# A change to a kernel

A Trainium2 kernel in raw Bass. Each change is traced through the code before it is run; then its result is given, and at the end why.

## The inputs

From the reference program:

~~~python
D_MODEL = 1024
BATCH = 1
SEQ = 512
DEPTH = 2
MEM_LEN = 256
EPS = 1e-6
N_EVEN = (DEPTH + 1) // 2
N_ODD = DEPTH // 2
HEAD_DIM = 64
SWA_Q_HEADS = (D_MODEL // 2) // HEAD_DIM
SWA_KV_HEADS = SWA_Q_HEADS // 4
WINDOW = 128
SWA_Q_COLS = SWA_Q_HEADS * HEAD_DIM
SWA_KV_COLS = SWA_KV_HEADS * HEAD_DIM
SWA_COLS = SWA_Q_COLS + 2 * SWA_KV_COLS
RWKV_HEADS = (D_MODEL // 2) // HEAD_DIM
RWKV_WIDTH = RWKV_HEADS * HEAD_DIM
RWKV_DECAY_RANK = 64
RWKV_A_RANK = 64
RWKV_GATE_RANK = 128
RWKV_COLS = 3 * RWKV_WIDTH + RWKV_DECAY_RANK + RWKV_A_RANK + RWKV_GATE_RANK
RWKV_LN_EPS = 64e-5
EVEN_IN_COLS = SWA_COLS + RWKV_COLS
EVEN_MIX_WIDTH = SWA_Q_COLS + RWKV_WIDTH
GLA_HEADS = 4
GLA_KEY_WIDTH = D_MODEL // 2
GLA_VAL_WIDTH = D_MODEL
GLA_DK = GLA_KEY_WIDTH // GLA_HEADS
GLA_DV = GLA_VAL_WIDTH // GLA_HEADS
GLA_GATE_RANK = 16
GLA_GATE_NORM = 16.0
GLA_CHUNK = 64
ODD_IN_COLS = 2 * GLA_KEY_WIDTH + 2 * GLA_VAL_WIDTH + GLA_GATE_RANK
XA_HEADS = 4
XA_HEAD_DIM = 128
~~~

The reference program's inputs, by name, type and shape:

~~~text
x: float32 [1, 512, 1024]
mem: float32 [1, 256, 1024]
norm_mix: float32 [2, 1024]
norm_xattn: float32 [2, 1024]
norm_moe: float32 [2, 1024]
norm_final: float32 [1024]
ev_w_in: float32 [1, 1024, 2560]
ev_sinks: float32 [1, 8]
ev_mu: float32 [1, 1792]
ev_w0: float32 [1, 512]
ev_w2: float32 [1, 64, 512]
ev_a0: float32 [1, 512]
ev_a2: float32 [1, 64, 512]
ev_g2: float32 [1, 128, 512]
ev_k_k: float32 [1, 512]
ev_k_a: float32 [1, 512]
ev_r_k: float32 [1, 8, 64]
ev_lnx_w: float32 [1, 512]
ev_lnx_b: float32 [1, 512]
ev_w_out: float32 [1, 1024, 1024]
od_w_in: float32 [1, 1024, 3088]
od_gate_up: float32 [1, 16, 512]
od_gate_b: float32 [1, 512]
od_onorm: float32 [1, 256]
od_w_out: float32 [1, 1024, 1024]
mem_norm: float32 [1024]
mem_wk: float32 [1024, 512]
mem_wv: float32 [1024, 512]
xa_wq: float32 [2, 1024, 512]
xa_wo: float32 [2, 512, 1024]
moe_w_group: float32 [2, 1024, 4]
moe_b_group: float32 [2, 4]
moe_w_expert: float32 [2, 1024, 32]
moe_b_expert: float32 [2, 32]
moe_w1: float32 [2, 32, 1024, 512]
moe_w3: float32 [2, 32, 1024, 512]
moe_w2: float32 [2, 32, 512, 1024]
~~~

## The kernel

This version passes the check below. Parts that the changes do not touch are left out, as marked.

~~~python
from contextlib import ExitStack
import concourse.bass as bass
from concourse import mybir
from concourse.alu_op_type import AluOpType as ALU
F32 = mybir.dt.float32
I32 = mybir.dt.int32
U32 = mybir.dt.uint32
ACT = mybir.ActivationFunctionType
AX = mybir.AxisListType
P = 128
SEQ, D, MEM = 512, 1024, 256
KD = D // P
# ... lines 13 to 15 left out
CH = 128
# ... lines 17 to 40 left out
LOADS = [("ev_kvx", 0), ("ev_q", 2), ("ev_k", 1), ("ev_r", 2), ("ev_v", 0), ("ev_o0", 1), ("ev_o1", 0),
# ... lines 42 to 61 left out
def use_of(name):
    slot, loaded, former = dict(LOADS)[name], 0, None
# ... lines 64 to 89 left out
def trunk(nc, a, hrows, out):
    with ExitStack() as ctx:
# ... lines 92 to 103 left out
        HT = sb("HT", [P, KD, SEQ])
        RING = cursor[0]
        W = [sb(f"W{i}", [P, 4096]) for i in range(6)]
        W8 = [w[:, :].rearrange("p (k n) -> p k n", k=8) for w in W]
        W4 = [w[:, :].rearrange("p (k n) -> p k n", k=4) for w in W]
        WORK = cursor[0]
        cursor[0] += 72 * KB
        ident = sb("ident", [P, P])
        ones = sb("ones", [P, P])
        pair = sb("pair", [P, P])
        tri = sb("tri", [P, 2, P])
# ... lines 115 to 123 left out
        def col(name, k):
            c = PARAMS[name][0] + k
            return par[:, c:c + 1]
# ... lines 127 to 184 left out
        gq = sb("gq", [P, 4, SEQ], at=WORK)
        gk = sb("gk", [P, 4, SEQ], at=WORK + 8 * KB)
        gv = sb("gv", [P, TT, D], at=WORK + 16 * KB)
        gl = sb("gl", [P, 4, SEQ], at=WORK + 32 * KB)
        og = sb("og", [P, KD, SEQ], at=WORK + 40 * KB)
# ... lines 190 to 196 left out
        gsq = sb("gsq", [P, KD, CH], at=S3)
        grs = sb("grs", [P, 4, CH], at=S3 + 4 * KB)
        gsn = sb("gsn", [P, 4, 256], at=S3 + 24 * KB)
        gkt = sb("gkt", [P, 512], at=S3 + 44 * KB)
        gat = sb("gat", [P, 4, CH], at=S3 + 46 * KB)
# ... lines 202 to 271 left out
        ps = ctx.enter_context(nc.psum_tensor("ps", [P, 8, 512], F32))
        s = {n: ctx.enter_context(nc.semaphore(n)) for n in (
            "v_step", "a_step", "g_step",
            "ident_in", "consts", "par_in", "par_turned", "par_ready", "x_in", "x_turned", "lora_in",
            "xt_ready", "sq_ready", "sq_added", "sum_ready", "rstd_ready", "h_ready", "proj_done", "proj_taken", "res_done",
            "sm_scored", "sm_max", "sm_exp", "sm_norm", "sm_turned", "sm_pt", "sm_pv", "sm_out",
            "shifted", "lora_done", "lora_taken", "kk_max", "pre_a", "pre_p", "post_v", "post_a", "post_p", "gate_done", "gate_in", "bonus_sum", "bonus_p", "bonus_in", "half_done", "half_in",
            "ck_scan", "ck_mid", "ck_cs", "ck_rh", "ck_sn", "ck_exp", "ck_el", "ck_vc", "ck_turned", "ck_tok", "ck_mat", "ck_masked", "ck_kmat", "ck_kraw", "ck_kmask", "ck_sd", "ck_y", "ck_y_in", "ck_s",
            "iv_tl", "iv_tr", "iv_u", "iv_ul", "iv_v", "iv_x", "akv_done", "akv_in", "wt_done", "wt_in", "u_done", "u_in",
            "g_cs", "g_exp", "g_scaled", "g_turned", "g_tok", "g_mat", "g_masked", "g_y", "g_sq", "g_sum", "g_ln", "g_rs",
            "g_added", "g_state", "g_half", "g_out",
            "mem_in", "mem_turned", "gup_in",
            "hh_half", "wr_in", "plan_v", "plan_a", "plan_p", "plan_g", "first_in", "slots_in", "h_turned", "h_taken", "h_stored",
            "xg_turned", "xgT_in", "hh_done", "hs_in", "hs_turned", "sl_in", "act_in", "y_done", "y_in",
            "xg_in", "spread_in", "added", "add_in", "gb_step", "go",
            "f_turned", "f_taken", "out_stored")}
        w_loaded = [ctx.enter_context(nc.semaphore(f"w_loaded{i}")) for i in range(3)]
        wa_in, w13_in, w2_in = ([ctx.enter_context(nc.semaphore(f"{n}{b}")) for b in range(2)] for n in ("wa_in", "w13_in", "w2_in"))
        block = ctx.enter_context(nc.Block())
        @block.sync
        def _(sp):
            sources = {
                "ev_kvx": [(W8[0][:, :, 0:256], a["ev_w_in"][0][:, 512:768]), (W8[0][:, :, 256:512], a["ev_w_in"][0][:, 2304:2560])],
                "ev_r": [(W8[2], a["ev_w_in"][0][:, 768:1280])],
                "ev_k": [(W8[1], a["ev_w_in"][0][:, 1280:1792])],
                "ev_v": [(W8[0], a["ev_w_in"][0][:, 1792:2304])],
                "xk": [(W8[2], a["mem_wk"])], "xv": [(W8[0], a["mem_wv"])],
                "xq0": [(W8[1], a["xa_wq"][0])], "xq1": [(W8[0], a["xa_wq"][1])],
                "xo0": [(W4[2], a["xa_wo"][0])], "xo1": [(W4[1], a["xa_wo"][1])],
                "od_q": [(W8[0], a["od_w_in"][0][:, 0:512])], "od_k": [(W8[1], a["od_w_in"][0][:, 512:1024])],
                "od_v0": [(W8[2], a["od_w_in"][0][:, 1024:1536])], "od_v1": [(W8[0], a["od_w_in"][0][:, 1536:2048])],
                "od_gd": [(W8[1][:, :, 0:16], a["od_w_in"][0][:, 2048:2064])],
                "od_og0": [(W8[2], a["od_w_in"][0][:, 2064:2576])], "od_og1": [(W8[0], a["od_w_in"][0][:, 2576:3088])],
                "od_o0": [(W8[1], a["od_w_out"][0][:, 0:512])], "od_o1": [(W8[2], a["od_w_out"][0][:, 512:1024])],
            }
            sources["ev_q"] = [(W8[2].rearrange("p k (j g d) -> p k j g d", j=4, g=2)[:, k, :, g, :],
                                a["ev_w_in"][0][k * P:k * P + P, 256 * g:256 * g + 256].rearrange("p (j d) -> p j d", j=4))
                               for k in range(KD) for g in range(2)]
            for h, name in enumerate(("ev_o0", "ev_o1")):
                w = a["ev_w_out"][0][:, 512 * h:512 * h + 512]
                dst = W8[dict(LOADS)[name]]
# ... lines 313 to 315 left out
            def load(name):
                slot, _, former = use_of(name)
                if former:
                    sp.wait_ge(s[former[0]], former[1])
                for dst, src in sources[name]:
                    if len(dst.shape) == 3 and len(src.shape) == 2:
                        src = src.rearrange("(k p) n -> p k n", p=P)
                    sp.dma_start(dst, src).then_inc(w_loaded[slot], 16)
            def up_half(L, b, e, half):
                k4 = slice(4 * half, 4 * half + 4)
                w1, w3 = (a[k][L][e][0].rearrange("(p k) n -> p k n", p=P) for k in ("moe_w1", "moe_w3"))
                sp.dma_start(W8[EXPERT[b]][:, k4, :], w1[:, k4, :]).then_inc((wa_in, w13_in)[half][b], 16)
                sp.dma_start(W8[EXPERT[b] + 1][:, k4, :], w3[:, k4, :]).then_inc((wa_in, w13_in)[half][b], 16)
# ... lines 329 to 386 left out
        def _(pool):
# ... lines 388 to 421 left out
            def even():
                def from_middle(c, t, CS=CS, Dp=Dp):
                    pool.wait_ge(s["ck_scan"], c + 1)
                    pool.sem_inc(s["go"], 1)
                    g.tensor_tensor(CS[:, :, :], CS[:, :, :], mid.unsqueeze(2).broadcast_to([P, 4, CH]), ALU.subtract).then_inc(s["ck_mid"], 1)
# ... lines 427 to 433 left out
                def mask_keys(c, i):
# ... lines 435 to 437 left out
                    g.tensor_tensor(part, part, tri[:, :, :].rearrange("p x t -> p (x t)").unsqueeze(1).broadcast_to([P, 2, 2 * CH]),
                                    ALU.mult).then_inc(s["ck_kmask"], 1)
                def mask_level(c, l):
                    pool.wait_ge(s["iv_u"], c * (2 * LEVELS - 2) + 2 * (l - 1))
                    g.tensor_tensor(TL[1][:, :, :], MA[c % 2][:, :, 1, 0, :],
                                    level[:, l, :].unsqueeze(1).broadcast_to([P, 4, CH]), ALU.mult).then_inc(s["iv_tr"], 1)
# ... lines 444 to 480 left out
                        st.then(ins)
                ins.then_inc(s["sq_added"], 1)
            def odd():
                for c in range(NCH):
                    y = HT[:, :, c * CH:c * CH + CH]
                    yh = y.rearrange("p (h u) t -> p h u t", u=2)
                    pool.wait_ge(s["g_rs"], c + 1)
                    g.tensor_tensor(yh, yh, grs[:, :, :].unsqueeze(2).broadcast_to([P, 4, 2, CH]), ALU.mult).then_inc(s["g_half"], 1)
                    pool.wait_ge(s["g_half"], c + 1)
                    g.tensor_tensor(y, y, og[:, :, c * CH:c * CH + CH], ALU.mult).then_inc(s["g_out"], 1)
            def moe(L, pairs):
                pool.wait_ge(s["h_ready"], 8 * (4 + 3 * L))
                st.then(g.iota(io[:, :], pattern=[[1, SEQ]], base=0, channel_multiplier=0, allow_small_or_imprecise_dtypes=True))
                st.then(g.iota(io64[:, :], pattern=[[64, 8]], base=0, channel_multiplier=0, allow_small_or_imprecise_dtypes=True))
                g.iota(tokid[:, :], pattern=[[P, TT]], base=1, channel_multiplier=1,
                       allow_small_or_imprecise_dtypes=True).then_inc(s["plan_g"], 1)
                def gather(column):
                    st2.then(g.tensor_copy(idc[:, :], column))
# ... lines 499 to 530 left out
        def _(act):
            st = Steps(act, s["a_step"])
            sc = nc.scalar
            n = {"proj": 0, "norm": 0, "xt": 8}
# ... lines 535 to 550 left out
            def norm(src, squares, width, early=False):
# ... lines 552 to 559 left out
                inverse_root(rs[:, 0:width], ps[:, 7, 0:width], D, 0).then_inc(s["rstd_ready"], 1)
            def inverse_root(dst, src, count, eps, sem=None, value=None):
                ins = sc.activation(dst, src, ACT.Ln, bias=cst[:, eps:eps + 1], scale=1.0 / count)
                if sem is None:
                    st.then(ins)
                else:
                    ins.then_inc(sem, 1)
                    act.wait_ge(sem, value)
                return sc.activation(dst, dst, ACT.Exp, scale=-0.5)
            def take(dst, src=None, last=True, func=ACT.Copy, **k):
                act.wait_ge(s["proj_done"], n["proj"] + 1)
                if src is None:
                    src = ps[:, n["proj"] % 2, :]
                ins = sc.activation(dst, src, func, **k)
                if last:
                    ins.then_inc(s["proj_taken"], 1)
                    n["proj"] += 1
            def even():
# ... lines 578 to 584 left out
                def swa_pt(b):
                    act.wait_ge(s["sm_turned"], b + 1)
                    sc.activation(spT[:, :].rearrange("p (b n) -> p b n", b=4), ps[:, 4:8, :], ACT.Copy).then_inc(s["sm_pt"], 1)
                def swa_out(b):
                    act.wait_ge(s["sm_pv"], b + 1)
                    sc.activation(SO[:, :, b * P:b * P + P], ps[:, 2, :].rearrange("p (j q) -> p j q", j=4), ACT.Copy).then_inc(s["sm_out"], 1)
# ... lines 591 to 597 left out
                def lora_tile(i):
                    j, r = i // 2, i % 2
                    act.wait_ge(s["lora_done"], i + 1)
                    sc.activation((SGt, At)[r][:, j, :], ps[:, LORA_BANK[i], :], ACT.Sigmoid,
                                  bias=col("ev_w0", 4 * r + j)).then_inc(s["lora_taken"], 1)
                def gate_tile(j):
                    act.wait_ge(s["gate_done"], j + 1)
                    sc.activation(GG[:, j, :], ps[:, 3, :], ACT.Copy).then_inc(s["gate_in"], 1)
                def square_keys(j):
                    act.wait_ge(s["shifted"], 3 + j)
                    sc.activation(Vt[:, j, :], Kt[:, j, :], ACT.Square, scale=col("ev_k_k", j)).then_inc(s["pre_a"], 1)
# ... lines 609 to 664 left out
                def turned(c, k):
                    act.wait_ge(s["ck_turned"], 4 * c + k + 1)
                    sc.activation(TOK[:, k, :], ps[:, TURN_BANK[k], :], ACT.Copy).then_inc(s["ck_tok"], 1)
                for c in range(NCH):
                    for k in range(4):
                        turned(c, k)
                    for i, (q, r) in enumerate(SCORES):
                        act.wait_ge(s["ck_kmat"], 4 * c + i + 1)
                        sc.activation(MK[:, 2 * q:2 * q + 2, r, :, :].rearrange("p j x t -> p j (x t)"),
                                      ps[:, 4 + 2 * q + r, :].rearrange("p (j n) -> p j n", j=2), ACT.Copy).then_inc(s["ck_kraw"], 1)
                    for l in range(1, LEVELS):
                        for r in range(2):
                            act.wait_ge(s["iv_u"], c * (2 * LEVELS - 2) + (2 * l + r - 1))
                            sc.activation(UL[r][:, :, :].rearrange("p j t -> p (j t)"), ps[:, r, :], ACT.Copy).then_inc(s["iv_ul"], 1)
                        if l == 2:
                            act.wait_ge(s["akv_done"], c + 1)
                            sc.activation(AKV[:, :], ps[:, 3, :], ACT.Copy).then_inc(s["akv_in"], 1)
# ... lines 682 to 684 left out
                    sc.activation(WT[:, :, :].rearrange("p j t -> p (j t)"), ps[:, 2, :], ACT.Copy).then_inc(s["wt_in"], 1)
                    act.wait_ge(s["u_done"], c + 1)
                    sc.activation(Us[:, :, :, :].rearrange("p j r v -> p (j r v)"), ps[:, 0, :], ACT.Copy).then_inc(s["u_in"], 1)
                    act.wait_ge(s["ck_y"], c + 1)
                    sc.activation(HT[:, 4:8, c * CH:c * CH + CH], ps[:, 3, :].rearrange("p (j t) -> p j t", j=4),
                                  ACT.Copy).then_inc(s["ck_y_in"], 1)
# ... lines 691 to 693 left out
                inverse_root(At[:, :, :], ps[:, 4:8, :], HD, 1).then_inc(s["post_a"], 1)
# ... lines 695 to 697 left out
                for q in range(4):
                    st.then(sc.activation(memT[:, 2 * q:2 * q + 2, :], ps[:, MEM_BANK[q], :].rearrange("p (k t) -> p k t", k=2), ACT.Copy))
                norm(memT, memN, MEM)
                n["xt"] += 8
            def cross(L):
                norm(XT, xsq, SEQ, early=True)
                if L == 0:
                    for j in range(4):
                        take(mkT[:, j, :], ps[:, n["proj"] % 2, 0:MEM])
# ... lines 707 to 714 left out
                def take_turned(h):
                    act.wait_ge(s["sm_turned"], off + h + 1)
                    sc.activation(xpT[h][:, :, :], ps[:, 2:4, :], ACT.Copy).then_inc(s["sm_pt"], 1)
# ... lines 718 to 733 left out
                for h in range(4):
                    act.wait_ge(s["sm_pv"], 4 + 4 * L + h + 1)
                    sc.activation(xo[:, h, :], ps[:, (n["proj"] + h) % 2, :], ACT.Copy).then_inc(s["sm_out"], 1)
                n["xt"] += 8
            def odd():
                norm(XT, HT, SEQ, early=True)
                act.dma_start(gup[:, :], a["od_gate_up"][0]).then_inc(s["gup_in"], 16)
                for t in (gq, gk):
# ... lines 742 to 744 left out
                    for t in range(TT):
                        take(gv[:, t, 512 * h:512 * h + 512])
                take(gdT[:, :], ps[0:16, n["proj"] % 2, :])
                for j in range(4):
                    take(gl[:, j, :], func=ACT.Identity, bias=col("od_gate_b", j))
                act.wait_ge(s["proj_taken"], n["proj"])
# ... lines 751 to 767 stand in the diff
                    sc.activation(gsq[:, :, :], y, ACT.Square).then_inc(s["g_sq"], 1)
                    sc.activation(HT[:, :, c * CH:c * CH + CH], y, ACT.Copy).then_inc(s["g_sq"], 1)
                    if c + 2 < NCH:
                        take_keys(c + 1)
# ... lines 772 to 778 stand in the diff
                    act.dma_start(wr[:, :, o:o + k], w[L].rearrange("(k p) n -> p k n", p=P)).then_inc(s["wr_in"], 16)
                norm(XT, HT, SEQ, early=True)
                for t in range(TT):
                    act.wait_ge(s["h_turned"], TT * L + t + 1)
                    sc.activation(hk[:, t, :].rearrange("p (k q) -> p k q", k=KD),
                                  ps[:, 2 * (t % 2):2 * (t % 2) + 2, :].rearrange("p b (q k) -> p k (b q)", k=KD), ACT.Copy).then_inc(s["h_taken"], 1)
                    act.wait_ge(s["h_taken"], TT * L + t + 1)
# ... lines 786 to 792 left out
                def take_hidden(b, i):
                    act.wait_ge(s["hh_done"], i * 2 + (pairs * 2 + (b + L + 3)))
                    sc.activation(hs[b][:, :].rearrange("p (k q) -> p k q", k=4), ps[:, 2 + b, :].rearrange("p (q k) -> p k q", k=4), ACT.Copy).then_inc(s["hs_in"], 1)
# ... lines 796 to 798 left out
                def take_y(b, i):
                    act.wait_ge(s["y_done"], i * 2 + (pairs * 2 + (b + L + 3)))
                    for h in range(2):
                        ins = sc.activation(ysb[64 * b:64 * b + 64, 512 * h:512 * h + 512], ps[64 * h:64 * h + 64, 6, :], ACT.Copy)
# ... lines 803 to 824 left out
            for t in range(TT):
                act.wait_ge(s["f_turned"], t + 1)
                sc.activation(osb[:, t, :].rearrange("p (b n) -> p b n", b=2), ps[:, 2 * (t % 2):2 * (t % 2) + 2, :], ACT.Copy).then_inc(s["f_taken"], 1)
        @block.tensor
        def _(pe):
            te = nc.tensor
            n = {"proj": 0, "norm": 0, "xt": 8, "added": 0}
            def mm(o, l, r, first=True, last=True):
                return te.matmul(o, l, r, start=first, stop=last)
# ... lines 834 to 837 left out
            for k in range(KD):
                for t in range(TT):
                    ins = te.transpose(ps[:, k, t * P:t * P + P], xin[:, t, k * P:k * P + P], ident[:, :])
                ins.then_inc(s["x_turned"], 1)
            def norm(dst, width):
# ... lines 843 to 849 left out
                for k in [0] + list(range(first, KD)):
                    if k or first == 1:
                        pe.wait_ge(s["sq_ready"], KD * n["norm"] + k + 1)
                    ins = mm(ps[:, 7, 0:width], ones[:, :], dst[:, k, :], k == 0, k == KD - 1 or first == KD)
# ... lines 854 to 857 left out
            def project(o, pairs, first=False):
                if n["proj"] >= 2:
                    pe.wait_ge(s["proj_taken"], n["proj"] - 1)
                for k, (l, r) in enumerate(pairs):
                    if first:
                        normed(k)
                    ins = mm(o, l, r, k == 0, k == len(pairs) - 1)
                n["proj"] += 1
                ins.then_inc(s["proj_done"], 1)
            def bank():
                return ps[:, n["proj"] % 2, :]
            def weights(name):
                slot, loaded, _ = use_of(name)
                pe.wait_ge(w_loaded[slot], loaded)
                return slot
# ... lines 873 to 885 left out
            def even():
# ... lines 887 to 889 left out
                te.transpose(ps[:, 0, 0:NPAR], prow[:, :], ident[0:NPAR, 0:NPAR]).then_inc(s["par_turned"], 1)
                mm(ps[:, 1, 0:80], ones[0:1, :], brow[0:1, :]).then_inc(s["par_turned"], 1)
                pe.wait_ge(s["consts"], 1)
                slot = weights("ev_kvx")
# ... lines 894 to 896 left out
                def lora_tile(i):
# ... lines 898 to 901 left out
                    mm(ps[:, LORA_BANK[i], :], lora[q, 0, j * P:j * P + P], X2[q, 0, :]).then_inc(s["lora_done"], 1)
                slot = weights("ev_q")
# ... lines 904 to 913 left out
                slot = dict(LOADS)["ev_kvx"]
                project(bank(), [(W8[slot][:, k, 0:P], HT[:, k, :]) for k in range(KD)])
                pe.wait_ge(s["proj_taken"], n["proj"] - 1)
# ... lines 917 to 922 left out
                def scores(b):
                    pe.wait_ge(s["proj_taken"], 8)
# ... lines 925 to 952 left out
                def sum_keys(j):
# ... lines 954 to 958 left out
                    mm(ps[:, 3 - j % 2, :], pair[:, :], Vt[:, j, :]).then_inc(s["pre_p"], 1)
                def gate_tile(j):
                    if j:
                        pe.wait_ge(s["gate_in"], j)
                    mm(ps[:, 3, :], lora[:, 1, j * P:j * P + P], X2[:, 1, :]).then_inc(s["gate_done"], 1)
# ... lines 964 to 979 left out
                for name in ("ev_k", "ev_r", "ev_v"):
                    slot = weights(name)
                    for j in range(4):
                        pe.wait_ge(s["proj_taken"], n["proj"] - 1)
# ... lines 984 to 1015 left out
                def open_chunk(c):
                    turn_chunk(c, 0)
                    turn_chunk(c, 1)
                    pe.wait_ge(s["ck_y_in"], c + 1)
                    turn_chunk(c, 2)
                    pe.wait_ge(s["ck_vc"], c + 1)
                    pe.wait_ge(s["ck_tok"], 4 * c + 1)
                    turn_chunk(c, 3)
                    score_keys(c)
                score_beta(0)
                pe.wait_ge(s["proj_taken"], n["proj"])
                pe.wait_ge(s["sm_out"], 4)
                open_chunk(0)
                for c in range(NCH):
                    pe.wait_ge(s["ck_tok"], c * 4 + 4)
                    for l in range(1, LEVELS):
# ... lines 1032 to 1042 left out
                        if c == NCH - 1 and l <= 4:
# ... lines 1044 to 1046 left out
                            mm(ps[:, BONUS_BANK[l - 1], :], pair[:, :], KKt[:, l - 1, :]).then_inc(s["bonus_sum"], 1)
# ... lines 1048 to 1140 left out
            def cross(L):
                norm(xsq, SEQ)
                if L == 0:
                    pe.wait_ge(s["h_ready"], 16)
                    slot = weights("xk")
                    for j in range(4):
                        project(ps[:, n["proj"] % 2, 0:MEM], [(W8[slot][:, k, P * j:P * j + P], memN[:, k, :]) for k in range(KD)])
                slot = weights(f"xq{L}")
                off = 4 * (L + 1)
                base = n["proj"]
                def queries(h):
                    project(bank(), [(W8[slot][:, k, P * h:P * h + P], HT[:, k, :]) for k in range(KD)], first=h == 0)
                def memory_values(t):
                    project(bank(), [(memN[:, k, t * P:t * P + P], W8[dict(LOADS)["xv"]][:, k, :]) for k in range(KD)])
                def scores(h):
                    pe.wait_ge(s["proj_taken"], base + h + 1)
                    if h >= 2:
                        pe.wait_ge(s["sm_exp"], off + h - 1)
                    for t in range(TT):
                        ins = mm(ps[:, 4 + 2 * (h % 2) + t // 2, MEM * (t % 2):MEM * (t % 2) + MEM], xq[:, h, t * P:t * P + P], mkT[:, h, :])
                    ins.then_inc(s["sm_scored"], 1)
                def turn(h):
# ... lines 1163 to 1165 left out
                    for u in range(MT):
                        for t in range(TT):
                            ins = te.transpose(ps[:, 2 + u, t * P:t * P + P], xp[:, h % 2, t, u * P:u * P + P], ident[:, :])
                    ins.then_inc(s["sm_turned"], 1)
                def pv(h):
                    if h < 2:
                        pe.wait_ge(s["proj_taken"], n["proj"] - 1 + h)
# ... lines 1173 to 1175 left out
                    for t in range(MT):
                        ins = mm(ps[:, (n["proj"] + h) % 2, :], mv[:, t, P * h:P * h + P], xpT[h][:, t, :], t == 0, t == MT - 1)
# ... lines 1178 to 1188 left out
                if L == 0:
                    weights("xv")
# ... lines 1191 to 1194 left out
                    pe.wait_ge(s["proj_taken"], n["proj"])
# ... lines 1196 to 1204 left out
                wo = weights(f"xo{L}")
# ... lines 1206 to 1208 left out
            def odd():
                norm(HT, SEQ)
                for name in ("od_q", "od_k"):
                    slot = weights(name)
                    for j in range(4):
                        project(bank(), [(W8[slot][:, k, P * j:P * j + P], HT[:, k, :]) for k in range(KD)],
                                first=name == "od_q" and j == 0)
                for name in ("od_v0", "od_v1"):
                    slot = weights(name)
                    for t in range(TT):
                        project(bank(), [(HT[:, k, t * P:t * P + P], W8[slot][:, k, :]) for k in range(KD)])
                slot = weights("od_gd")
                project(ps[0:16, n["proj"] % 2, :], [(W8[slot][:, k, 0:16], HT[:, k, :]) for k in range(KD)])
                pe.wait_ge(s["gup_in"], 16)
# ... lines 1223 to 1244 stand in the diff
                    pe.wait_ge(s["g_state"], c + 1)
                    if c:
                        pe.wait_ge(s["g_sq"], 2 * c)
                    for e in range(KD):
                        o = ps[:, 2 + e // 4, P * (e % 4):P * (e % 4) + P]
                        mm(o, gv[:, c, e * P:e * P + P], gat[:, e // 2, :], True, False)
                        ins = mm(o, gsn[:, e // 2, P * (e % 2):P * (e % 2) + P], gq[:, e // 2, t], False, True)
                    ins.then_inc(s["g_y"], 1)
                    if c + 1 < NCH:
                        pe.wait_ge(s["g_tok"], c + 1)
                        for h in range(4):
                            ins = mm(ps[:, 4 + h // 2, 256 * (h % 2):256 * (h % 2) + 256], gkt[:, h * P:h * P + P], gv[:, c, 256 * h:256 * h + 256])
                        ins.then_inc(s["g_added"], 1)
                        open_chunk(c + 1)
# ... lines 1259 to 1265 stand in the diff
                    return lambda mt: [(W8[slots[mt // 4]][:, k, P * (mt % 4):P * (mt % 4) + P], HT[:, k, cols]) for k in range(KD)]
                pe.wait_ge(s["g_out"], NCH // 2)
                pe.wait_ge(s["g_sq"], 2 * NCH)
                for mt in range(KD):
                    if mt >= 2:
                        pe.wait_ge(s["half_in"], KD + mt - 1)
                    for k, (l, r) in enumerate(tiles(slice(0, SEQ // 2))(mt)):
                        ins = mm(ps[:, 2 + mt % 2, 0:SEQ // 2], l, r, k == 0, k == KD - 1)
                    ins.then_inc(s["half_done"], 1)
                pe.wait_ge(s["g_out"], NCH)
                pe.wait_ge(s["g_tok"], NCH - 1)
                residual(tiles(slice(SEQ // 2, SEQ)), KD, at=0, cols=slice(SEQ // 2, SEQ))
            def moe(L, pairs):
                norm(HT, SEQ)
                pe.wait_ge(s["wr_in"], 32 * (L + 1))
                for t in range(TT):
                    for k in range(KD):
                        if t == 0:
                            normed(k)
                        ins = mm(ps[:, 4, 64 * t:64 * t + NR], HT[:, k, t * P:t * P + P], wr[:, k, :], k == 0, k == KD - 1)
                ins.then_inc(s["plan_p"], 1)
                for t in range(TT):
                    if t >= 2:
                        pe.wait_ge(s["h_taken"], TT * L + t - 1)
                    for k in range(KD):
                        ins = te.transpose(ps[:, 2 * (t % 2) + k // 4, P * (k % 4):P * (k % 4) + P], HT[:, k, t * P:t * P + P], ident[:, :])
                    ins.then_inc(s["h_turned"], 1)
                pe.wait_ge(s["plan_v"], PLAN_V * L + 3)
                for t in range(TT):
                    for u in range(t + 1):
                        mm(ps[:, 5, NX * t:NX * t + NX], (tri[:, 0, :] if u == t else ones[:, :]), msk[:, u, :], u == 0, u == t)
                for u in range(TT):
                    ins = mm(ps[:, 5, P:P + NX], ones[:, :], msk[:, u, :], u == 0, u == TT - 1)
                ins.then_inc(s["plan_p"], 1)
                pe.wait_ge(s["plan_v"], PLAN_V * L + 4)
                for v, table in enumerate((bhot, bgate)):
                    for b in range(2):
                        for i in range(8):
                            ins = mm(ps[64 * b:64 * b + 64, 6, 32 * v:32 * v + NPAIR], rhot[:, i, :],
# ... lines 1305 to 1312 left out
                def turn_rows(arrived):
                    pe.wait_ge(s["xg_in"], arrived)
                    for k in range(KD):
                        ins = te.transpose(ps[:, k // 4, P * (k % 4):P * (k % 4) + P], xg[:, k * P:k * P + P], ident[:, :])
                    ins.then_inc(s["xg_turned"], 1)
                def add_pair(free):
                    for k in range(KD):
                        free(k)
                        ins = mm(ps[:, SUM_BANKS[k % 4], :], ysb[:, k * P:k * P + P], spread[:, :])
                        ins.then_inc(s["added"], 1)
                def up(b, i):
# ... lines 1324 to 1326 left out
                    for k in range(KD):
# ... lines 1328 to 1331 left out
                        mm(ps[0:64, 2 + b, :], x, W8[EXPERT[b]][:, k, :], k == 0, k == KD - 1)
                        ins = mm(ps[64:128, 2 + b, :], x, W8[EXPERT[b] + 1][:, k, :], k == 0, k == KD - 1)
                    ins.then_inc(s["hh_done"], 1)
                def turn_hidden(b, i):
# ... lines 1336 to 1339 left out
                    for f in range(4):
                        ins = te.transpose(ps[:, 4, f * P:f * P + P], hs[b][:, f * P:f * P + P], ident[:, :])
# ... lines 1342 to 1398 left out
        def _(dve):
# ... lines 1400 to 1402 left out
            def bcast(ap, shape):
                return ap.broadcast_to(shape)
# ... lines 1405 to 1413 left out
            def norm(src, dst, width, gain, first):
                n["norm"] += 1
                dve.wait_ge(s["rstd_ready"], n["norm"])
                for k in range(KD):
                    ve.scalar_tensor_tensor(dst[:, k, :], src[:, k, :], col(gain, first + k), rs[:, 0:width], ALU.mult, ALU.mult).then_inc(s["h_ready"], 1)
# ... lines 1419 to 1426 left out
            def even():
# ... lines 1428 to 1438 left out
                def end_softmax(b):
# ... lines 1440 to 1442 left out
                    ve.tensor_tensor(sp[:, :, :], sp[:, :, :], bcast(srec.unsqueeze(2), [P, 8, 2 * P]), ALU.mult).then_inc(s["sm_norm"], 1)
                tiles = [X2[:, 0, :], X2[:, 1, :]] + [t[:, j, :] for t in (Kt, Rt, Vt) for j in range(4)]
                def shift(i):
                    dst = tiles[i]
                    dve.wait_ge(s["proj_taken"], i + 1 if i < 2 else i + 7)
                    ve.tensor_tensor(dst[:, 1:SEQ], dst[:, 1:SEQ], shf[:, i % 2, 0:SEQ - 1], ALU.add).then_inc(s["shifted"], 1)
                def cumulate(t, CS=CS):
# ... lines 1450 to 1452 left out
                    ve.tensor_copy(mid.unsqueeze(2), CS[:, :, CH // 2 - 1:CH // 2]).then_inc(s["ck_scan"], 1)
# ... lines 1454 to 1530 left out
                def weighted_keys(j):
                    ve.scalar_tensor_tensor(KKt[:, j, :], Rt[:, j, :], col("ev_r_k", j), Kt[:, j, :], ALU.mult, ALU.mult).then_inc(s["bonus_p"], 1)
# ... lines 1533 to 1538 left out
                for c in range(NCH):
# ... lines 1540 to 1572 left out
                    if c + 1 < NCH:
# ... lines 1574 to 1577 left out
                        st.then(ve.tensor_tensor(Sf, Sf, bcast(fp.unsqueeze(2), [P, 4, P]), ALU.mult))
# ... lines 1579 to 1589 left out
                for j in range(4):
                    ins = ve.scalar_tensor_tensor(SGt[:, j, :], HT[:, 4 + j, :], col("ev_lnx_w", j), GG[:, j, :], ALU.mult, ALU.mult)
# ... lines 1592 to 1604 left out
            def cross(L):
# ... lines 1606 to 1612 left out
                def weigh(h):
# ... lines 1614 to 1616 left out
                    ve.tensor_tensor(xp[:, h % 2, :, :], xp[:, h % 2, :, :], bcast(srec[:, q].unsqueeze(2), [P, 4, MEM]), ALU.mult).then_inc(s["sm_norm"], 1)
# ... lines 1618 to 1626 left out
            def odd():
                norm(XT, HT, SEQ, "norm_mix", 8)
                dve.wait_ge(s["proj_taken"], 51)
# ... lines 1630 to 1632 left out
                for c in range(NCH):
                    for j in range(4):
                        ins = ve.tensor_tensor_scan(gcs[:, j, c * CH:c * CH + CH], ones[:, :], gl[:, j, c * CH:c * CH + CH], 0.0, ALU.mult, ALU.add)
                st.then(ins)
                cs = gcs[:, :, :].rearrange("p h (c t) -> p (h c) t", t=CH)
                mids = gmid[:, :, :].rearrange("p h c -> p (h c)").unsqueeze(2)
                st.then(ve.tensor_copy(mids, cs[:, :, CH // 2 - 1:CH // 2]))
                ve.tensor_tensor(cs, cs, bcast(mids, [P, 4 * NCH, CH]), ALU.subtract).then_inc(s["g_cs"], 1)
                dve.wait_ge(s["g_exp"], 1)
                ve.memset(gnext[:, :, :], 1.0)
                ve.scalar_tensor_tensor(gq[:, :, :], gq[:, :, :], P ** -0.5, gep[:, :, :], ALU.mult, ALU.mult)
                st.then(ve.tensor_copy(gmid[:, :, :], gep[:, :, :].rearrange("p h (c t) -> p h c t", t=CH)[:, :, :, CH - 1]))
# ... lines 1645 to 1658 stand in the diff
                        ve.tensor_tensor(gsn[:, :, :], gsn[:, :, :], bcast(gnext[:, :, c:c + 1], [P, 4, 256]), ALU.mult).then_inc(s["g_state"], 1)
                for mt in range(KD):
                    dve.wait_ge(s["half_done"], KD + mt + 1)
                    cols = slice(0, SEQ // 2)
                    ve.tensor_tensor(XT[:, mt, cols], ps[:, 2 + mt % 2, cols], XT[:, mt, cols], ALU.add).then_inc(s["half_in"], 1)
                residual(at=0, cols=slice(SEQ // 2, SEQ))
            def moe(L, pairs):
# ... lines 1666 to 1670 left out
                st.then(ve.tensor_tensor(lg[:, :, :], ps[:, 4, 0:256].rearrange("p (t n) -> p t n", t=TT)[:, :, 0:NR],
                                         bcast(bc[:, o:o + NR].unsqueeze(1), [P, TT, NR]), ALU.add))
# ... lines 1673 to 1679 left out
                ve.tensor_tensor(gex[:, :, :], lg[:, :, 0:NG], bcast(g8[:, :, 0:1], [P, TT, NG]), ALU.subtract).then_inc(s["plan_v"], 1)
                st.then(ve.tensor_copy(gidx[:, :].unsqueeze(2), gi8[:, :, 0:1]))
                st.then(ve.tensor_tensor(ogh[:, :, :], bcast(io[:, 0:NG].unsqueeze(1), [P, TT, NG]),
                                         bcast(gidx[:, :].unsqueeze(2), [P, TT, NG]), ALU.is_equal))
                prod = cmp[:, 0:TT * NX].rearrange("p (t e g) -> p t e g", t=TT, e=NE)
                for g in range(NG):
                    ins = ve.tensor_tensor(prod[:, :, :, g], lg[:, :, NG + NE * g:NG + NE * g + NE], bcast(ogh[:, :, g:g + 1], [P, TT, NE]), ALU.mult)
# ... lines 1687 to 1694 left out
                ve.tensor_tensor(dv[:, :].unsqueeze(2), e8[:, :, 1:2], e8[:, :, 0:1], ALU.subtract).then_inc(s["plan_v"], 1)
                st.then(ve.tensor_copy(eid[:, :, :], ei8[:, :, 0:2]))
                st.then(ve.scalar_tensor_tensor(eid[:, :, :], bcast(gidx[:, :].unsqueeze(2), [P, TT, 2]), float(NE), eid[:, :, :], ALU.mult, ALU.add))
                st.then(ve.tensor_tensor(oh[:, :, :, :].rearrange("p t c e -> p (t c) e"), bcast(io[:, 0:NX].unsqueeze(1), [P, 8, NX]),
                                         bcast(eid[:, :, :].rearrange("p t c -> p (t c)").unsqueeze(2), [P, 8, NX]), ALU.is_equal))
# ... lines 1700 to 1704 left out
                st.then(ve.tensor_tensor(c8, bcast(cn[:, :].unsqueeze(2), [P, NX, 8]), bcast(io64[:, :].unsqueeze(1), [P, NX, 8]), ALU.is_gt))
                st.then(ve.tensor_reduce(nb[:, :], c8, AX.X, ALU.add))
                st.then(ve.tensor_scalar(nb[:, 0:1], nb[:, 0:1], 1.0, None, ALU.max))
                st.then(ve.tensor_tensor_scan(pend[:, :], ones[:, 0:NX], nb[:, :], 0.0, ALU.mult, ALU.add))
                st.then(ve.tensor_tensor(pst[:, :], pend[:, :], nb[:, :], ALU.subtract))
                def experts_of(lo, hi):
                    ce = cmp[:, 0:(hi - lo) * NX].rearrange("p (b e) -> p b e", e=NX)
                    st.then(ve.tensor_tensor(ce, bcast(pend[:, :].unsqueeze(1), [P, hi - lo, NX]),
                                             bcast(io[:, lo:hi].unsqueeze(2), [P, hi - lo, NX]), ALU.is_le))
# ... lines 1714 to 1724 left out
                st.then(ve.tensor_tensor(pe8, oh8, bcast(pst[:, :].unsqueeze(1), [P, 8, NX]), ALU.mult))
                st.then(ve.tensor_reduce(selp[:, :], pe8, AX.X, ALU.add))
                r8 = cmp[:, 0:64].rearrange("p (i k) -> p i k", k=8)
                st.then(ve.tensor_tensor(r8, bcast(selr[:, :].unsqueeze(2), [P, 8, 8]), bcast(io64[:, :].unsqueeze(1), [P, 8, 8]), ALU.is_ge))
# ... lines 1729 to 1732 left out
                st.then(ve.tensor_tensor(rhot[:, :, :], bcast(io[:, 0:BLK].unsqueeze(1), [P, 8, BLK]), bcast(brk[:, :].unsqueeze(2), [P, 8, BLK]), ALU.is_equal))
                st.then(ve.tensor_tensor(bhot[:, :, :], bcast(io[:, 0:NBLK].unsqueeze(1), [P, 8, NBLK]), bcast(blk[:, :].unsqueeze(2), [P, 8, NBLK]), ALU.is_equal))
# ... lines 1735 to 1738 left out
                st.then(ve.reciprocal(gate[:, :, 0:1], pg[:, :].unsqueeze(2)))
                st.then(ve.tensor_tensor(gate[:, :, 1:2], gate[:, :, 0:1], ee[:, :].unsqueeze(2), ALU.mult))
                st.then(ve.tensor_tensor(bgate[:, :, :], bhot[:, :, :], bcast(gate[:, :, :].rearrange("p t c -> p (t c)").unsqueeze(2), [P, 8, NBLK]), ALU.mult))
# ... lines 1742 to 1809 left out
~~~

## The check

Each version is built for the chip and then run in the instruction-level simulator with its race detector on. The run must end, and the outputs must be finite and agree with the reference within bounds. A version can fail by a data race, a semaphore race, a deadlock, NaN or inf, wrong values, a read of memory that it has not written, or a refusal by the build. The simulator fills memory that was never written with NaN and refuses most reads of bytes that still belong to an earlier tile.

## Change 1, to the kernel above

~~~diff
--- before.py
+++ after.py
@@ -751,17 +751,18 @@
                 st.then(sc.activation(ge[:, :, :], gl[:, :, :], ACT.Abs))
                 st.then(sc.activation(ge[:, :, :], ge[:, :, :], ACT.Exp, scale=-1.0))
                 sc.activation(ge[:, :, :], ge[:, :, :], ACT.Ln, bias=1.0).then_inc(s["pre_a"], 1)
+                def take_keys(c):
+                    act.wait_ge(s["g_turned"], c + 1)
+                    sc.activation(gkt[:, :], ps[:, 7, :], ACT.Copy).then_inc(s["g_tok"], 1)
                 for j in range(KD):
                     take(og[:, j, :], func=ACT.Silu)
+                    if j == KD - 2:
+                        take_keys(0)
                     if j == 2:
                         act.wait_ge(s["g_cs"], 1)
                         sc.activation(gep[:, :, :], gcs[:, :, :], ACT.Exp, scale=1.0 / GATE_NORM)
                         sc.activation(gem[:, :, :], gcs[:, :, :], ACT.Exp, scale=-1.0 / GATE_NORM)
                         sc.activation(gfirst[:, :, :], gmid[:, :, :], ACT.Exp, scale=1.0 / GATE_NORM).then_inc(s["g_exp"], 1)
-                def take_keys(c):
-                    act.wait_ge(s["g_turned"], c + 1)
-                    sc.activation(gkt[:, :], ps[:, 0, :], ACT.Copy).then_inc(s["g_tok"], 1)
-                take_keys(0)
                 for c in range(NCH):
                     act.wait_ge(s["g_y"], c + 1)
                     y = ps[:, 2:4, :].rearrange("p b (k t) -> p (b k) t", k=4)
@@ -772,7 +773,7 @@
                     act.wait_ge(s["g_sum"], c + 1)
                     if c:
                         act.wait_ge(s["g_half"], c)
-                    inverse_root(grs[:, :, :].rearrange("p h t -> p (h t)"), ps[:, 6, :], 256, 0, s["g_ln"], c + 1).then_inc(s["g_rs"], 1)
+                    inverse_root(grs[:, :, :].rearrange("p h t -> p (h t)"), ps[:, 0, :], 256, 0, s["g_ln"], c + 1).then_inc(s["g_rs"], 1)
                 n["xt"] += 8
             def moe(L, pairs):
                 for o, k, w in ((0, NG, a["moe_w_group"]), (NG, NX, a["moe_w_expert"])):
@@ -1223,22 +1224,23 @@
                 pe.wait_ge(s["proj_taken"], n["proj"])
                 for j in range(4):
                     project(bank(), [(gup[:, P * j:P * j + P], gdT[:, :])])
-                for name in ("od_og0", "od_og1"):
-                    slot = weights(name)
-                    for j in range(4):
-                        project(bank(), [(W8[slot][:, k, P * j:P * j + P], HT[:, k, :]) for k in range(KD)])
-                pe.wait_ge(s["proj_taken"], n["proj"])
-                pe.wait_ge(s["g_scaled"], 1)
                 def open_chunk(c):
                     t = slice(c * CH, c * CH + CH)
                     if c + 1 < NCH:
                         for h in range(4):
-                            ins = te.transpose(ps[:, 0, h * P:h * P + P], gk[:, h, t], ident[:, :])
+                            ins = te.transpose(ps[:, 7, h * P:h * P + P], gk[:, h, t], ident[:, :])
                         ins.then_inc(s["g_turned"], 1)
                     for h in range(4):
-                        ins = mm(ps[:, 1, h * P:h * P + P], gk[:, h, t], gq[:, h, t])
+                        ins = mm(ps[:, 6, h * P:h * P + P], gk[:, h, t], gq[:, h, t])
                     ins.then_inc(s["g_mat"], 1)
-                open_chunk(0)
+                for name in ("od_og0", "od_og1"):
+                    slot = weights(name)
+                    for j in range(4):
+                        if name == "od_og1" and j == 3:
+                            pe.wait_ge(s["g_scaled"], 1)
+                            open_chunk(0)
+                        project(bank(), [(W8[slot][:, k, P * j:P * j + P], HT[:, k, :]) for k in range(KD)])
+                pe.wait_ge(s["proj_taken"], n["proj"])
                 for c in range(NCH):
                     t = slice(c * CH, c * CH + CH)
                     pe.wait_ge(s["g_masked"], c + 1)
@@ -1259,7 +1261,7 @@
                     pe.wait_ge(s["g_sq"], 2 * c + 1)
                     for h in range(4):
                         for u in range(2):
-                            ins = mm(ps[:, 6, h * P:h * P + P], ones[:, :], gsq[:, 2 * h + u, :], u == 0, u == 1)
+                            ins = mm(ps[:, 0, h * P:h * P + P], ones[:, :], gsq[:, 2 * h + u, :], u == 0, u == 1)
                     ins.then_inc(s["g_sum"], 1)
                 slots = [weights("od_o0"), weights("od_o1")]
                 def tiles(cols):
@@ -1645,14 +1647,19 @@
                 st.then(ve.tensor_tensor(gnext[:, :, 0:NCH - 1], gmid[:, :, 0:NCH - 1], gfirst[:, :, 1:NCH], ALU.mult))
                 ve.tensor_tensor(gk[:, :, :], gk[:, :, :], gem[:, :, :], ALU.mult).then_inc(s["g_scaled"], 1)
                 ve.memset(gsn[:, :, :], 0.0).then_inc(s["g_state"], 1)
+                def mask(c):
+                    dve.wait_ge(s["g_mat"], c + 1)
+                    ve.tensor_tensor(gat[:, :, :], ps[:, 6, :].rearrange("p (h t) -> p h t", h=4),
+                                     bcast(tri[:, 1, :].unsqueeze(1), [P, 4, CH]), ALU.mult).then_inc(s["g_masked"], 1)
                 for j in range(KD):
+                    if j == KD - 1:
+                        mask(0)
                     dve.wait_ge(s["proj_taken"], 52 + j)
                     ins = ve.tensor_scalar(og[:, j, :], og[:, j, :], col("od_onorm", j % 2), None, ALU.mult)
                 dve.wait_ge(s["g_state"], 1)
                 for c in range(NCH):
-                    dve.wait_ge(s["g_mat"], c + 1)
-                    ve.tensor_tensor(gat[:, :, :], ps[:, 1, :].rearrange("p (h t) -> p h t", h=4),
-                                     bcast(tri[:, 1, :].unsqueeze(1), [P, 4, CH]), ALU.mult).then_inc(s["g_masked"], 1)
+                    if c:
+                        mask(c)
                     if c + 1 < NCH:
                         dve.wait_ge(s["g_added"], c + 1)
                         st.then(ve.tensor_tensor(gsn[:, :, :], ps[:, 4:6, :].rearrange("p b (h v) -> p (b h) v", h=2), gsn[:, :, :], ALU.add))
~~~

### Trace

1. Hunks in the diff's order.
- ACT `odd`: `take_keys` moves above the `og` loop and reads bank 7 instead of bank 0. `take_keys(0)` runs after the take of `j == KD - 2`. Touches `gkt`, `g_turned`, `g_tok`.
- ACT: `inverse_root` reads bank 0 instead of 6 (`grs`, `g_ln`, `g_rs`).
- PE: `open_chunk` transposes into bank 7 and scores into bank 6. `open_chunk(0)` runs before the eighth `og` projection; `g_scaled` is awaited there.
- PE: the sums of `gsq` go to bank 0 (`g_sum`).
- DVE: `mask(c)` reads bank 6 and writes `gat`. `mask(0)` runs before the `j == 7` scaling of `og`; `mask(1..3)` stay in the chunk loop (`g_mat`, `g_masked`).

2. Counts. DVE waits `proj_taken` 51 after the `gl` tiles and `52 + j` for `og[j]`, so the eighth `og` projection is number 59, index 58, in bank 0; the seventh is in bank 1. All `og` takes end at `proj_taken` 59.

3. Can the early `open_chunk(0)` deadlock? PE has issued seven `og` projections when it waits `g_scaled >= 1`. ACT takes j = 0, 1, 2, then waits `g_cs` 1, which DVE raises before its `og` loop, and raises `g_exp` 1. DVE then raises `g_scaled` 1. PE goes on, raising `g_turned` 1 and `g_mat` 1. ACT takes j = 3..6 and only then waits `g_turned >= 1`, while the seventh projection lies ahead of `open_chunk(0)` on PE. DVE scales j = 0..6 on `proj_taken` 52..58, then `mask(0)` waits `g_mat` 1. The eighth projection waits `proj_taken` 58-1+1 = 57 or 58 at most, which ACT reaches before `take_keys(0)`. No cycle.

4. Bank 7. Its former user is the norm's sum, read by the Ln of `inverse_root`. That read precedes `rstd_ready`, DVE's `h_ready`, and the projections gated by `normed`. For chunk 1, transposes follow `pe.wait_ge(s["g_tok"], c + 1)` with c = 0, so `take_keys(0)` has read the bank. For c = 1 the same wait is 2. `open_chunk(3)` does no transpose, and `take_keys` runs for 0, 1, 2. Ordered.

5. Bank 6. The first write comes after `g_scaled`, behind every earlier DVE read. The write for chunk c + 1 follows `pe.wait_ge(s["g_masked"], c + 1)`, which the mask of chunk c raises. Ordered, first trip through last.

6. Bank 0. At c = 0 the sums follow `pe.wait_ge(s["proj_taken"], n["proj"])`, which is 59. At c = 2, say, PE waits `g_sq` 5. ACT's Square that raises it stands behind `act.wait_ge(sem, value)` on `g_ln` 2, so the Ln of chunk 1 has finished its read. After the loop, `g_out` 4 implies `g_half` 4, `g_rs` 4 and Ln 3. The body of `residual` is left out, but banks 0, 1, 6 and 7 have all been released by then through `g_out` 4, `proj_taken` 59, `g_masked` 4 and `g_tok` 3.

7. Accumulation flags. The Trainium skill's PSUM page says that a first matmul clears bits across a whole bank and its quadrants. The `u == 0, u == 1` pairs complete one after another, and `open_chunk(0)` touches banks 6 and 7 while projections use 0 and 1. No open group is disturbed.

8. SBUF targets. `gkt` and `gat` are now written while the last `og` tile is pending. The addresses of the buffers on lines 190 to 196 are left out. Both writes lie behind `g_scaled`, therefore after DVE's reads of `gep` and `gem`, and `og` sits at `WORK + 40 * KB`. The value of `S3` is also left out, so nothing printed shows an overlap.

9. What else did the moved mask carry? In the old code every `og` scaling came before the mask of chunk 0 on DVE. The scaling itself increments nothing: `ins = ve.tensor_scalar(og[:, j, :], ...)`, and `ins` is never given an increment. Pool reads `og` in `g.tensor_tensor(y, y, og[:, :, c * CH:c * CH + CH], ALU.mult)` after waiting only `g_rs` and its own `g_half`. What told Pool that the scaling was done was `g_masked` 1, raised later on DVE's in-order queue, carried through PE and ACT.

10. Does that chain still cover `og[:, 7, :]`? New DVE order: scale 0..6, `mask(0)` raising `g_masked` 1, wait `proj_taken` 59, scale 7. So `g_masked` 1 now precedes scale 7. Follow Pool's c = 0 backwards. `g_rs` 1 needs Ln and Exp, which need `g_sum` 1. PE before that waits `proj_taken` 59 (ACT), `g_masked` 1 (before scale 7), `g_state` 1 (the memset, before the `og` loop), `g_tok` 1 (ACT) and `g_sq` 1 (ACT). PE's `open_chunk(1)` waits for nothing from DVE. ACT's waits in trip 0 are `g_y` 1, `g_turned` 2 and `g_sum` 1, all PE's.

11. Is there another DVE increment after scale 7 on the way? The next ones are `v_step` from `st.then`, `g_state` 2 and `g_masked` 2. PE awaits the latter two only in trip c = 1, and Pool awaits none of them. Thus DVE's read and write of `og[:, 7, 0:512]` and Pool's read of `og[:, 7, 0:128]` at c = 0 have no order. Pool's later trips are covered, since `g_masked` 2 follows scale 7.

12. Weighing. Deadlock and PSUM bank reuse close. The unordered pair on `og` tile 7 remains: in time DVE would likely finish well ahead, so values would probably be right, but no semaphore says so, and a detector working by order finds it on every schedule. No printed Pool, ACT or PE line supplies the missing edge. The forecast is a data race between DVE's last `og` scaling and Pool's first multiplication by `og`.

Verdict before the run: it fails with a data race (chance of passing: 8 in 100).

### Result

The version failed with a data race.

~~~text
RaceCondition: Single-core race (core 0)
READ(og_125) without proper synchronization with prior op WRITE(og_125) which is DVE instruction #678, but this READ is only synchronized with DVE instructions through #677.
Prior Instruction I-6787 : DVE TensorScalarPtr wait:S[proj_taken]>=59 out=[dt.float32@og_125_set+3584:[[4096, 128], [1, 512]]] in=[dt.float32@og_125_set+3584:[[4096, 128], [1, 512]], dt.float32@par_62_set+111:[[112, 128], [1, 1]]] op0=AluOpType.mult reverse0=False op1=AluOpType.bypass reverse1=False apply_transpose=False is_tensor_scalar_addr=False is_scalar_tensor_tensor=False is_tensor_tensor_scan=False negate_second_output=False 
Current Instruction I-1146 :  PL TensorTensor wait:S[g_half]>=1 out=[dt.float32@HT_50_set:[[4096, 128], [512, 8], [1, 128]]] in=[dt.float32@HT_50_set:[[4096, 128], [512, 8], [1, 128]], dt.float32@og_125_set:[[4096, 128], [512, 8], [1, 128]]] op=AluOpType.mult  update:S[g_out]++1
~~~

## Trying a fix

Steps 9 to 11 found this: I-6787, DVE #678, is scale 7 (`proj_taken` 59, offset 3584); I-1146 is Pool's chunk-0 product. #677 is likely `mask(0)`. Scale 7 needs its own increment, awaited by Pool; `g_scaled` 2 keeps the mask early.

~~~diff
--- before.py
+++ after.py
@@ -482,4 +482,5 @@
                 ins.then_inc(s["sq_added"], 1)
             def odd():
+                pool.wait_ge(s["g_scaled"], 2)
                 for c in range(NCH):
                     y = HT[:, :, c * CH:c * CH + CH]
@@ -1657,4 +1658,5 @@
                     dve.wait_ge(s["proj_taken"], 52 + j)
                     ins = ve.tensor_scalar(og[:, j, :], og[:, j, :], col("od_onorm", j % 2), None, ALU.mult)
+                ins.then_inc(s["g_scaled"], 1)
                 dve.wait_ge(s["g_state"], 1)
                 for c in range(NCH):
~~~

Pool now starts its products behind scale 7, and DVE's order covers the earlier tiles. The second increment follows `proj_taken` 59, hence PE's passed wait for `g_scaled` 1, so it cannot race that wait. Scale 7 needs nothing from Pool's loop, so no cycle appears. `odd` runs once, as `N_ODD` is 1. The remaining risk is a left-out use of `g_scaled`, or a second overlap that this race hid; both seem unlikely. Chance of passing: 88 in 100.

The patched version passed the check.

The pass confirms that the added edge cures the race, with `mask(0)` still early; the patched version was not run on a chip. "Scale 7 needs its own increment" is too strong: a Pool wait for `g_state` 2 or `g_masked` 2 would also stand behind that scaling. The wait before Pool's loop also holds the first `grs` product, which reads no `og`; placed before the `og` product, it would give up less.

## Why change 1 failed

The deciding rule is that a read of what another engine wrote needs a wait chained to an increment at or after that write. It follows from the code and the race message. Before the change, all eight scalings preceded the chunk 0 mask on DVE's in-order queue, so the mask's increment covered them. The Trainium skill's page "Trainium Architecture — The Big Picture" calls unsynced concurrent access to the same memory a real hazard, so a chip is exposed too; whether its timing would show it was not run.

The trace in hindsight. The forecast was right, by the right cause, found in steps 9 to 11. Step 3 is false in "58-1+1 = 57 or 58 at most": `project` waits `n["proj"] - 1`, which is 57 at index 58. Step 10 is false in "`g_y` 1, `g_turned` 2 and `g_sum` 1, all PE's": `inverse_root` also waits ACT's own `g_ln` 1. Neither changes the finding. Step 8 left `S3` open, and step 6 argued past the unseen body of `residual`, from the release of all four banks. The pass of the patched version shows no fault from either, nor from the deadlock and bank questions, in the simulator. Step 12's remark that values would probably be right was not tested.

To carry over. When an instruction that raises a semaphore is moved ahead of others on its in-order queue, list which reads and writes of those others were covered only by that semaphore, follow each to the conflicting accesses on other engines, and check for another increment, at or after the listed access, that these wait for directly or through other engines.
